# A change to a kernel

A Trainium2 kernel in raw Bass. Each change is traced through the code before it is run; then its result is given, and at the end why.

## The inputs

From the reference program:

~~~python
D_MODEL = 1024
BATCH = 1
SEQ = 256
DEPTH = 2
D_FF = 2816
CHUNK = 128
A_GROUPS = 4
A_GROUP_CH = 128
A_HALF = A_GROUPS * A_GROUP_CH
N_HEADS = 8
HEAD_DIM = 64
ATT_W = N_HEADS * HEAD_DIM
IDX_HEADS = 8
IDX_DIM = 64
TOPK_MAX = 256
Q_BLOCK = 128
ROPE_THETA = 10000.0
EPS = 1e-6
SPLIT_SIZES = (A_HALF, A_HALF, ATT_W, ATT_W, ATT_W, IDX_HEADS * IDX_DIM, IDX_DIM, IDX_HEADS, D_MODEL, D_MODEL)
SPLIT_POINTS = tuple(int(v) for v in np.cumsum(SPLIT_SIZES)[:-1])
N_IN = int(sum(SPLIT_SIZES))
N_HEADS_2 = 4
BRANCH_WIDTH = N_HEADS_2 * HEAD_DIM
N_BRANCHES = 4
RMS_EPS = 1e-6
DSW_PATTERNS = ((128, 1), (512, 4), (2048, 16))
MLA_Q_RANK = 192
MLA_KV_RANK = 128
MLA_NOPE_DIM = 64
MLA_ROPE_DIM = 32
MLA_V_DIM = 64
NSA_CMP_BLOCK = 32
NSA_CMP_STRIDE = 16
NSA_CMP_HIDDEN = 128
NSA_SEL_BLOCK = 64
NSA_TOP_N = 16
NSA_WINDOW = 512
NSA_KV_DIM = 64
NSA_FORCE_SCORE = 1e9
N_ALIBI_HEADS = 8
D_IN = sum(w for _, w in IN_SPLITS)
_drawn_inputs = setup_inputs
def setup_inputs(seed=0):
    out = dict(first_inputs(seed))
    for name, value in second_inputs(seed + 1).items():
        if name != "x":
            out[name + "_2"] = value
    return out
def setup_inputs(seed=0):
    import zlib
    import numpy as np
    out = dict(_drawn_inputs(seed))
    spreads = {}
    factors = {'b_gate': 7.769,
     'gmlp_ln_g': 4.687,
     'gmlp_ln_b': 8.0,
     'mla_q_norm_2': 8.0,
     'mla_kv_norm_2': 7.045,
     'nsa_pos_2': 4.08,
     'nsa_b1_2': 8.0,
     'nsa_b2_2': 8.0,
     'b_merge_2': 8.0}
    for name, (base, spread) in spreads.items():
        noise = np.random.default_rng([zlib.crc32(name.encode()), seed]).standard_normal(out[name].shape)
        drawn = base * np.exp(spread * noise) if base else spread * noise
        out[name] = __import__('jax').numpy.asarray(drawn.astype(out[name].dtype))
    for name, factor in factors.items():
        out[name] = (out[name] * factor).astype(out[name].dtype)
    return out
~~~

## The kernel

This version passes the check below. Parts that the changes do not touch are left out, as marked.

~~~python
from contextlib import ExitStack
import numpy as np
import concourse.bass as bass
from concourse import mybir
ALU = mybir.AluOpType
ACT = mybir.ActivationFunctionType
AX = mybir.AxisListType
F32 = mybir.dt.float32
F16 = mybir.dt.float16
BF16 = mybir.dt.bfloat16
P = 128
D = 1024
T = 256
TT = T // P
DEPTH = 2
DK = D // P
FF = 2816
FK = FF // P
EPS = 1e-6
NEG = -1e30
TAKEN = -3e38
PACK = 384
HD = 64
BW = 256
TOPK = 64
NCMP = 15
# ... lines 27 to 30 left out
STAGES = ("F0", "A0", "F1", "F2", "A1", "F3", "B0", "B1", "N2")
# ... lines 32 to 36 left out
STREAMS = {s: 2 if s == "B0" else 1 for s in STAGES}
RAW_BANK = (5, 7)
ROOT_BANK = (6, 4)
# ... lines 40 to 147 left out
def half_keys(s):
    return ([(s, n, 2) for n in range(HEAD[s])] + [(s, n, t) for t in range(TT) for n in range(HEAD[s], DK)])
def half_of(s, n, t):
    return (s, n, 2 if n < HEAD[s] else t)
def span(t):
    return slice(0, T) if t == 2 else slice(t * P, t * P + P)
# ... lines 154 to 156 left out
    at, out = 0, {}
# ... lines 158 to 176 left out
    def by(self, key):
        assert self.keys[self.n] == key, (self.sem.name, self.keys[self.n], key)
        self.n += 1
        return self.sem
    def at(self, key):
        return self.sem, self.count[key]
# ... lines 183 to 189 left out
def build(nc, x_in, w_in, par_in, gm_in, const_in, out):
    ctx = ExitStack()
    with ctx:
        def sb(name, shape, dtype=F32):
            return ctx.enter_context(nc.sbuf_tensor(name, shape, dtype))
        def signal(name, keys):
            return Signal(nc, ctx, name, keys)
# ... lines 197 to 199 left out
        xT = sb("xT", [P, DK, T])
# ... lines 201 to 205 left out
        small_eps = sb("small_eps", [P, TT])
        rcol_n = sb("rcol_n", [P, 2, TT])
        half_bias = sb("half_bias", [P, DEPTH * 6 * DK])
        ones = sb("ones", [P, P])
        eps = sb("eps", [P, 2])
        sq = sb("sq", [P, 2, T])
        acc = sb("acc", [P, T])
        diag = sb("diag", [P, T])
        rcol = sb("rcol", [P, 2, TT])
        WORK = 21200
        work = sb("work", [P, WORK])
        ps = ctx.enter_context(nc.psum_tensor("ps", [P, 8, 512], F32))
# ... lines 218 to 233 left out
        def param(name):
            a, b = PAR[name]
            return par[:, a:b]
# ... lines 237 to 294 left out
        rope_b2, _ = area(e, 4, T)
        cmp_pT, e = area(e, 4, T)
        outs, _ = area(0, DK, T)
        sq_n, e = area(16384, 2, T)
        acc_n, _ = area(e, T)
        x_landed = [ctx.enter_context(nc.semaphore(f"x_landed{i}")) for i in range(4)]
        par_landed = ctx.enter_context(nc.semaphore("par_landed"))
        ident_landed = ctx.enter_context(nc.semaphore("ident_landed"))
        con_landed = ctx.enter_context(nc.semaphore("con_landed"))
        gm_landed = ctx.enter_context(nc.semaphore("gm_landed"))
        slot_landed = [ctx.enter_context(nc.semaphore(f"slot{j}_landed")) for j in range(SLOTS)]
        written = ctx.enter_context(nc.semaphore("written"))
        def chunk_landed(c):
            return slot_landed[c % SLOTS], 16 * (c // SLOTS + 1)
        norms = STAGES
        split = signal("split", [(c, h) for c in range(NCHUNK) if SPLIT[c] for h in range(2) if SIZE[c] > HALF * h])
        done = signal("done", tile_order())
        chunk_done = signal("chunk_done", [c for c in range(NCHUNK) if LAST[c][1]])
        x_done = signal("x_done", [k for s in STAGES[1:] for k in half_keys(s)])
        half_done = signal("half_done", [(s, n) for s in STAGES[:-1] for n in range(HEAD[after(s)], DK)])
# ... lines 315 to 321 stand in the diff
        rooted = signal("rooted", by_half)
        inverted = signal("inverted", by_half)
        diag_made = signal("diag_made", by_half)
        spread = signal("spread", by_half)
        inverted_n = signal("inverted_n", ["N1"])
        diag_n = signal("diag_n", ["N1"])
        spread_n = signal("spread_n", ["N1"])
        x_normed = signal("x_normed", range(DK))
        inner = [s for s in norms if s != "N2"]
        normed = signal("normed", [(s, k, t) for s in inner for t in range(TT) for k in range(DK)])
        high = signal("high", [(s, k, t) for s in inner for t in range(TT) for k in range(DK)])
        low = signal("low", [(s, k, t) for s in inner for t in range(TT) for k in range(DK)])
        last_out = signal("last_out", range(DK))
        silu_done = signal("silu_done", [(s, j) for s in FFNS for j in range(FK)])
        hid_raw = signal("hid_raw", [(s, j) for s in FFNS for j in range(FK)])
        hid_high = signal("hid_high", [(s, j) for s in FFNS for j in range(FK)])
        hid_low = signal("hid_low", [(s, j) for s in FFNS for j in range(FK)])
        mixers = [s for s in STAGES if s in MIX_A + MIX_B]
        roped = {s: ROPED_A if s in MIX_A else ROPED_B for s in mixers}
        cos_done = signal("cos_done", [(s,) + r for s in mixers for r in roped[s]])
# ... lines 342 to 381 left out
        cmp_exps = signal("cmp_exps", MIX_B)
        cmp_probs = signal("cmp_probs", MIX_B)
        cmp_turned = signal("cmp_turned", MIX_B)
        cmp_copied = signal("cmp_copied", MIX_B)
        cmp_mixed = signal("cmp_mixed", MIX_B)
        stick_scores = signal("stick_scores", MIX_B)
        stick_z = signal("stick_z", MIX_B)
        stick_ln = signal("stick_ln", MIX_B)
        stick_sp = signal("stick_sp", MIX_B)
        stick_sums = signal("stick_sums", MIX_B)
        stick_exponent = signal("stick_exponent", MIX_B)
        stick_probs = signal("stick_probs", MIX_B)
        stick_mixed = signal("stick_mixed", MIX_B)
        merge_tanh = signal("merge_tanh", [(s, br, n) for s in MIX_B for br in range(4) for n in range(DK)])
        merged = signal("merged", [(s, br, n) for s in MIX_B for br in range(3) for n in range(DK)])
        def taken(s, tile):
            by_dve = ROPED_A if s in MIX_A else BY_DVE_B
            return (taken_dve if tile in by_dve else taken_act).at((s,) + tile)
        def layer(s):
# ... lines 401 to 406 stand in the diff
            return v.rearrange("p (o m) -> p o m", o=1).to_broadcast([P, n, v.shape[-1]])
        with nc.Block() as block:
            @block.sync
            def _(sp):
                def chunk(c):
                    if c >= SLOTS:
                        end, runs_on = LAST[c - SLOTS]
                        sp.wait_ge(*(chunk_done.at(c - SLOTS) if runs_on else done.at(end)))
                    sp.dma_start(ring[:, c % SLOTS, 0:SIZE[c]], w_in[:, START[c]:START[c + 1]]
                                 ).then_inc(slot_landed[c % SLOTS], 16)
                for i in range(4):
                    sp.dma_start(xT[:, 2 * i:2 * i + 2, :], x_in[:, 2 * i:2 * i + 2, :]).then_inc(x_landed[i], 16)
                for c in range(NCHUNK):
                    if c == 3:
                        sp.dma_start(con[:, P:NCONST], const_in[:, P:NCONST]).then_inc(con_landed, 16)
                    if c == SLOTS:
                        sp.dma_start(gm[:, :], gm_in[0]).then_inc(gm_landed, 16)
                    if c == PLACE["F2", "gate", 8][0][0]:
                        sp.wait_ge(*done.at(("A0", "out", DK - 1)))
# ... lines 426 to 443 left out
            def _(pe):
                seen = set()
                def weights(c, a, b):
                    for h in range(a // HALF, (b - 1) // HALF + 1):
                        if (c, h) not in seen:
                            seen.add((c, h))
# ... lines 450 to 453 left out
                def step(bank, key, k, kt, rhs, m=P, ends=True):
# ... lines 455 to 459 left out
                    mm = nc.tensor.matmul(bank, w_low[:, slot, a:a + m], rhs(k, 0), start=False, stop=(k == kt - 1))
                    if ends and k == kt - 1:
                        mm.then_inc(done.by(key), 1)
                    elif ends and PLACE[key][k + 1][0] != c:
                        mm.then_inc(chunk_done.by(c), 1)
                    return mm
                def tile(bank, key, kt, rhs, m=P):
                    for k in range(kt):
                        step(bank, key, k, kt, rhs, m)
                def tile_tok(bank, key, piece, t, n):
                    for k in range(DK):
                        c, a = PLACE[piece][k]
                        weights(c, a, a + n)
                        slot, at_rest = c % SLOTS, (lambda part: hP[:, k, part, t * P:t * P + P])
                        nc.tensor.matmul(bank, at_rest(0), w_high[:, slot, a:a + n], start=(k == 0), stop=False)
                        nc.tensor.matmul(bank, at_rest(0), w_low[:, slot, a:a + n], start=False, stop=False)
                        mm = nc.tensor.matmul(bank, at_rest(1), w_high[:, slot, a:a + n], start=False, stop=(k == DK - 1))
                    mm.then_inc(done.by(key), 1)
                def h_part(k, part):
                    return hP[:, k, part, :]
# ... lines 480 to 490 stand in the diff
                    nc.tensor.matmul(ps[:, ROOT_BANK[t], 0:P], ones[:, :], diag[:, span(t)], start=True, stop=True
                                     ).then_inc(spread.by((s, t)), 1)
                def first_tiles(s, keys):
                    for t in range(TT):
                        for k in range(DK):
                            pe.wait_ge(*low.at((s, k, t)))
                            for b, key in enumerate(keys):
                                behind = FIRST_LAG[b] if s == "F0" and t == 0 else 0
                                for j in range(k - behind, k - behind + 1 if k < DK - 1 else DK):
                                    if j >= 0:
                                        step(ps[:, b, span(t)], key, j, DK, lambda k, part: hP[:, k, part, span(t)], ends=(t == 1))
                            if s != "F0" and t == 0 and k == 1:
                                norm_sums(s, 1)
                            if s != "F0" and t == 0 and k == 4:
                                norm_spread(s, 1)
                def last_tiles(s, kind, kt, rhs, sums_at, spread_at):
                    nxt = after(s)
                    for n in range(HEAD[nxt], DK):
                        for k in range(kt):
                            mm = step(ps[:, n, 0:P], (s, kind, n), k, kt, lambda k, part: rhs(k, part)[:, 0:P], ends=False)
                        mm.then_inc(half_done.by((s, n)), 1)
                    i = 0
                    for n in range(HEAD[nxt], DK):
                        pe.wait_ge(*x_done.at(half_of(nxt, LATE_BANK[n], 0)))
                        for k in range(kt):
                            step(ps[:, LATE_BANK[n], 0:P], (s, kind, n), k, kt, lambda k, part: rhs(k, part)[:, P:T])
                            i += 1
                            if i == sums_at:
                                norm_sums(nxt, 0)
                            if i == spread_at:
                                norm_spread(nxt, 0)
# ... lines 522 to 545 left out
                def scores(s, u, q, k):
                    for h in range(0, 4, 2):
                        for i in range(2):
                            nc.tensor.matmul(ps[:, 4 + h + i, 0:P], q(h + i)[:, 0:P], k(h + i)[:, 0:P], start=True, stop=True)
                        for i in range(2):
                            mm = nc.tensor.matmul(ps[:, 4 + h + i, P:PACK], q(h + i)[:, P:T], k(h + i)[:, 0:T],
                                                  start=True, stop=True)
                    mm.then_inc(scores_ready.by((s, u)), 1)
                def turn(s, u):
                    pe.wait_ge(*probs_ready.at((s, u)))
                    for h in range(4):
                        for a in range(0, PACK, P):
                            mm = nc.tensor.transpose(ps[:, 4 + h, a:a + P], probs[:, h, a:a + P], const("ident"))
                    mm.then_inc(turned.by((s, u)), 1)
                def mix_values(v):
                    for h in range(4):
                        o = HD * (h % 2)
                        nc.tensor.matmul(ps[o:o + HD, 4 + h // 2, 0:T], v(0, h), probsT[:, h, 0:T], start=True, stop=False)
                        mm = nc.tensor.matmul(ps[o:o + HD, 4 + h // 2, P:T], v(1, h), probsT[:, h, T:PACK],
                                              start=False, stop=True)
                    return mm
# ... lines 567 to 569 left out
                def mixer_a(s):
# ... lines 571 to 628 left out
                    for g in range(4):
                        for t in range(TT):
                            mm = nc.tensor.matmul(ps[:, 4 + g, t * P:t * P + P], va_tok[:, t, g * P:g * P + P],
                                                  gmlp("w_s")[:, g * P:g * P + P], start=True, stop=True)
                        mm.then_inc(tokens_mixed.by((s, g)), 1)
# ... lines 634 to 646 left out
                def mixer_b(s):
# ... lines 648 to 656 left out
                    def gemm(kind, n):
# ... lines 658 to 667 left out
                        elif kind == "lat":
                            for j in range(3):
                                pe.wait_ge(*lat_squared.at((s, j)))
                            for t in range(TT):
                                ts = slice(t * P, t * P + P)
                                nc.tensor.matmul(ps[:, b, t:t + 1], lat_sq[:, 0, ts], ones[:, 0:1], start=True, stop=False)
                                nc.tensor.matmul(ps[:, b, t:t + 1], lat_sq[0:HD, 1, ts], ones[0:HD, 0:1], start=False, stop=True)
                                mm = nc.tensor.matmul(ps[:, b, 2 + t:3 + t], lat_sq[:, 2, ts], ones[:, 0:1], start=True, stop=True)
                            mm.then_inc(done.by(end), 1)
                        elif kind == "rkv":
                            pe.wait_ge(*lat_spread.at(s))
                            nc.tensor.matmul(ps[:, b, 0:T], ones[:, :], diag[:, :], start=True, stop=True
# ... lines 680 to 698 left out
                        elif kind == "hid":
                            pe.wait_ge(*blk_low.at(s))
                            for k in range(16):
                                ks = slice(k * NCMP, (k + 1) * NCMP)
                                mm = parts(ps[:, b, 0:NCMP], (s, "w1", n), k, 0, P, lambda part: blkP[:, n, part, ks], k == 0, k == 15)
                            mm.then_inc(done.by(end), 1)
# ... lines 705 to 736 left out
                    if s == "B0":
                        pe.wait_ge(*diag_n.at("N1"))
                        nc.tensor.matmul(ps[:, 5, 0:T], ones[:, :], diag[:, :], start=True, stop=True).then_inc(spread_n.by("N1"), 1)
# ... lines 740 to 779 left out
                    for h in range(4):
                        for t in range(TT):
                            a = (h // 2 * TT + t) * NCMP
                            mm = nc.tensor.matmul(ps[:, 4 + h % 2, a:a + NCMP], head(c_qkT, 0, h)[:, t * P:t * P + P],
                                                  half(k_cmpT, h), start=True, stop=True)
                    mm.then_inc(cmp_scores.by(s), 1)
                    merge(0, 6)
                    pe.wait_ge(*cmp_probs.at(s))
                    for h in range(4):
                        for t in range(TT):
                            a = (h * TT + t) * NCMP
                            mm = nc.tensor.transpose(ps[0:NCMP, 6 + h // 2, (h % 2 * TT + t) * P:(h % 2 * TT + t + 1) * P],
                                                     cmp_p[:, a:a + NCMP], const("ident"))
                    mm.then_inc(cmp_turned.by(s), 1)
                    merge(0, 7)
                    pe.wait_ge(*cmp_copied.at(s))
                    for h in range(4):
                        o = HD * (h % 2)
                        mm = nc.tensor.matmul(ps[o:o + HD, 4 + h // 2, 0:T], v_cmp[0:NCMP, :], cmp_pT[0:NCMP, h, :],
                                              start=True, stop=True)
                    mm.then_inc(cmp_mixed.by(s), 1)
# ... lines 801 to 803 left out
                    for h in range(4):
                        q, k = head(d_qkT, 0, h), head(d_qkT, 2, h)
                        nc.tensor.matmul(ps[:, 4 + h, 0:T], k[:, 0:P], q, start=True, stop=True)
                        mm = nc.tensor.matmul(ps[:, 4 + h, T:PACK], k[:, P:T], q[:, P:T], start=True, stop=True)
                    mm.then_inc(stick_scores.by(s), 1)
# ... lines 809 to 811 left out
                    for h in range(4):
# ... lines 813 to 815 left out
                        mm = nc.tensor.matmul(ps[:, 4 + h, P:T], ones[:, :], sp_h[:, T:PACK], start=False, stop=True)
                    mm.then_inc(stick_sums.by(s), 1)
# ... lines 818 to 828 left out
                    if s in ("F0", "N2"):
                        for t in range(TT) if s == "F0" else (1,):
                            norm_sums(s, t)
                        for t in range(TT) if s == "F0" else (1,):
                            norm_spread(s, t)
                    if s in FFNS:
                        ffn(s)
                    elif s in MIX_A:
                        mixer_a(s)
                    elif s in MIX_B:
                        mixer_b(s)
            @block.scalar
            def _(act):
                own = Chain(nc, ctx, act, "act_chain")
                def square(s, n, t):
                    if s == "F0":
                        act.wait_ge(x_landed[n // 2], 16)
                    else:
                        act.wait_ge(*x_done.at((s, n, t)))
# ... lines 848 to 865 stand in the diff
                    else:
                        nc.scalar.activation(rcol[:, 0, t:t + 1], sums_x, ACT.Sqrt, scale=1.0 / D, bias=eps[:, 0:1]
                                             ).then_inc(rooted.by((s, t)), 1)
                def diagonal(s, t):
                    act.wait_ge(*inverted.at((s, t)))
                    nc.scalar.activation(diag[:, span(t)], const("ident"), ACT.Copy, scale=rcol[:, 1, t:t + 1]
                                         ).then_inc(diag_made.by((s, t)), 1)
                def high_part(s, k, t):
                    act.wait_ge(*normed.at((s, k, t)))
                    nc.scalar.activation(hP[:, k, 0, span(t)], ps[:, RAW_BANK[k % 2], 0:P], ACT.Copy
                                         ).then_inc(high.by((s, k, t)), 1)
                def first_norm(s):
                    for n in range(DK):
                        square(s, n, 2)
                    root(s, 0), root(s, 1)
                    act.wait_ge(ident_landed, 16)
                    diagonal(s, 0), diagonal(s, 1)
                    for t in range(TT):
                        for k in range(DK):
                            high_part(s, k, t)
                def norm(s):
                    nc.scalar.preload_act_table(ACT.Sqrt)
# ... lines 888 to 921 left out
                    if s == "B0":
                        act.wait_ge(*inverted_n.at("N1"))
                        for t in range(TT):
                            ins = nc.scalar.activation(diag[:, span(t)], const("ident"), ACT.Copy, scale=rcol_n[:, 1, t:t + 1])
# ... lines 926 to 935 left out
                def exps(s, u, scale=1.0):
                    act.wait_ge(*shifts_ready.at((s, u)))
                    for h in range(4):
                        for t, (a, b) in enumerate(HALVES):
                            ins = nc.scalar.activation(ps[:, 4 + h, a:b], ps[:, 4 + h, a:b], ACT.Exp,
                                                       scale=scale, bias=negmax[:, t, h:h + 1], accum_out=sums[:, t, h:h + 1])
# ... lines 942 to 948 left out
                def mixer_a(s):
# ... lines 950 to 957 left out
                    def take(kind, n):
                        b = BANK_A[kind, n]
                        act.wait_ge(*done.at((s, kind, n)))
                        if kind == "wi":
                            ins = nc.scalar.activation(wi_tok[:, n, :], ps[:, b, 0:8], ACT.Copy, scale=idx_scale)
# ... lines 963 to 969 left out
                        else:
                            g = n + DK * (kind == "gb")
                            at = 2 * DK * layer(s) + g
                            ins = nc.scalar.activation(tanh_g[:, g, :], ps[:, b, 0:T], ACT.Tanh, scale=0.5,
# ... lines 974 to 1010 left out
                    nc.scalar.activation(small[:, 20:22], small[:, 13:16:2], ACT.Sqrt, bias=eps[:, 0:1]
# ... lines 1012 to 1022 left out
                def mixer_b(s):
# ... lines 1024 to 1032 left out
                    def gate(kind, n):
# ... lines 1034 to 1037 left out
                        nc.scalar.activation(sig2[:, i % 4, :], ps[:, BANK_B[kind, n], 0:T], ACT.Tanh, scale=0.5
                                             ).then_inc(gate_tanh.by((s, kind, n)), 1)
                    def latent(j, kind, rows, dst):
                        b = BANK_B[kind, 0]
                        act.wait_ge(*done.at((s, kind, 0)))
                        nc.scalar.activation(lat_sq[0:rows, (0, 2, 1)[j], :], ps[0:rows, b, 0:T], ACT.Square
                                             ).then_inc(lat_squared.by((s, j)), 1)
                        nc.scalar.activation(dst, ps[0:rows, b, 0:T], ACT.Copy, scale=latent_gain(l, j, rows)
                                             ).then_inc(lat_high.by((s, j)), 1)
                    def take(kind, n):
# ... lines 1048 to 1059 left out
                        elif kind == "bv":
                            act.wait_ge(*lat_rooted.at(s))
                            ins = nc.scalar.activation(b_v[:, n, :], ps[:, b, 0:BW], ACT.Copy, scale=lat_r[:, 2 + n:3 + n])
                        elif kind == "rkv":
                            ins = nc.scalar.activation(kv_scale, src, ACT.Copy)
                        elif kind == "lat":
                            nc.scalar.activation(lat_std[:, 0:2], ps[:, b, 0:2], ACT.Sqrt, scale=0.5, bias=eps[:, 1:2])
                            ins = nc.scalar.activation(lat_std[:, 2:4], ps[:, b, 2:4], ACT.Sqrt, scale=1.0 / P, bias=eps[:, 0:1])
                        elif kind == "cvg":
                            nc.scalar.activation(c_g[:, n, :], ps[:, b, P:140], ACT.Tanh, scale=0.5
                                                 ).then_inc(cg_tanh.by((s, n)), 1)
                            ins = nc.scalar.activation(c_vg[:, n, :], ps[:, b, 0:P], ACT.Copy)
                        elif kind == "hid":
                            ins = nc.scalar.activation(cmp_hid[:, n, :], ps[:, b, 0:NCMP], ACT.Gelu_apprx_tanh,
                                                       bias=param("b1")[:, 2 * l + n:2 * l + n + 1])
                        elif kind == "kcmp":
                            ins = nc.scalar.activation(k_cmpT, ps[:, b, 0:NCMP], ACT.Identity, bias=param("b2_k")[:, l:l + 1])
# ... lines 1077 to 1081 left out
                    def merge(br, n):
# ... lines 1083 to 1092 left out
                        nc.scalar.activation(sig2[:, p % 4, :], ps[:, b, 0:T], ACT.Tanh, scale=0.5, bias=half_bias[:, at:at + 1]
# ... lines 1094 to 1101 left out
                    for t in range(TT):
                        ins = nc.scalar.activation(diag[:, t * P:t * P + P], const("ident"), ACT.Copy, scale=lat_r[:, 2 + t:3 + t])
# ... lines 1104 to 1147 left out
                    own.link(nc.scalar.activation(ps[:, 4:8, 0:PACK], ps[:, 4:8, 0:PACK], ACT.Exp, scale=-1.0))
# ... lines 1149 to 1160 left out
                            z_parts(s, n - 1, zP, 5 + 2 * ((n - 1) % 2))
                    z_parts(s, DK - 1, zP, 7)
                act.dma_start(par[:, :], par_in).then_inc(par_landed, 16)
                act.dma_start(con[:, 0:P], const_in[:, 0:P]).then_inc(ident_landed, 16)
                nc.scalar.preload_act_table(ACT.Sqrt)
                act.wait_ge(*set_up.at("memory"))
                for s in STAGES:
                    if s == "F0":
                        first_norm(s)
                    else:
                        norm(s)
                    if s in FFNS:
                        ffn(s)
                    elif s in MIX_A:
                        mixer_a(s)
                    elif s in MIX_B:
                        mixer_b(s)
            @block.vector
            def _(dve):
                chain = Chain(nc, ctx, dve, "dve_chain")
                def add_square(s, n, t):
                    for i in range(STREAMS[s]):
                        dve.wait_ge(*squared.at((s, n, t, i)))
                        if n == 1:
                            dve.wait_ge(*squared.at((s, 0, 2, i)))
                        else:
# ... lines 1187 to 1198 stand in the diff
                def scaled(s, k, t):
                    dve.wait_ge(*spread.at((s, t)))
                    g = (both_gains if s == "B0" else param("g_" + s))[:, k:k + 1]
                    x, r = xT[:, k, span(t)], ps[:, ROOT_BANK[t], 0:P]
                    if s == "N2":
                        ins = nc.vector.scalar_tensor_tensor(outs[:, k, span(t)], x, g, r, ALU.mult, ALU.mult)
                        if t == 1:
                            ins.then_inc(last_out.by(k), 1)
                        return
                    if k >= 2:
                        dve.wait_ge(*low.at((s, k - 2, t)))
                    elif t == 1:
                        dve.wait_ge(*low.at((s, k + 6, 0)))
                    nc.vector.scalar_tensor_tensor(ps[:, RAW_BANK[k % 2], 0:P], x, g, r, ALU.mult, ALU.mult
                                                   ).then_inc(normed.by((s, k, t)), 1)
                def low_part(s, k, t):
                    if s == "N2":
                        return
                    dve.wait_ge(*high.at((s, k, t)))
                    nc.vector.tensor_tensor(hP[:, k, 1, span(t)], ps[:, RAW_BANK[k % 2], 0:P], hP[:, k, 0, span(t)], ALU.subtract
                                            ).then_inc(low.by((s, k, t)), 1)
                def row_tiles(s, t):
                    scaled(s, 0, t)
                    for k in range(1, DK):
                        scaled(s, k, t)
                        low_part(s, k - 1, t)
                    low_part(s, DK - 1, t)
# ... lines 1226 to 1228 left out
                def update(s, kind, n, t, scale):
# ... lines 1230 to 1233 left out
                    b = LATE_BANK[n] if t == 1 else n
                    y = ps[:, b, 0:T] if t == 2 else ps[:, b, 0:P]
                    nc.vector.scalar_tensor_tensor(xT[:, n, span(t)], y, scale, xT[:, n, span(t)], ALU.mult, ALU.add
                                                   ).then_inc(x_done.by((after(s), n, t)), 1)
                def ffn(s):
                    for j in range(FK):
                        b = 2 * (j % 4) + 1
                        dve.wait_ge(*done.at((s, "up", j)))
                        dve.wait_ge(*silu_done.at((s, j)))
                        nc.vector.tensor_tensor(ps[:, b, 0:T], sig[:, j % 4, :], ps[:, b, 0:T], ALU.mult
                                                ).then_inc(hid_raw.by((s, j)), 1)
                        dve.wait_ge(*hid_high.at((s, j)))
                        nc.vector.tensor_tensor(hidden[:, j, 1, :], ps[:, b, 0:T], hidden[:, j, 0, :], ALU.subtract
                                                ).then_inc(hid_low.by((s, j)), 1)
                    nxt = after(s)
                    for n in range(6):
                        update(s, "down", n, 2, 0.5)
                        if n:
                            add_square(nxt, n, 2)
# ... lines 1253 to 1258 stand in the diff
                    add_square(nxt, 6, 1)
                    for k in range(1, 6):
                        scaled(nxt, k, 0)
                        low_part(nxt, k - 1, 0)
# ... lines 1263 to 1268 stand in the diff
                    row_tiles(nxt, 1)
                def updates_out(s, scale):
                    nxt = after(s)
                    for n in range(4):
                        update(s, "out", n, 2, scale)
                    for n in range(1, 4):
                        add_square(nxt, n, 2)
                    for n in range(4, 7):
# ... lines 1277 to 1282 stand in the diff
                    update(s, "out", 5, 1, scale)
                    add_square(nxt, 5, 1)
                    scaled(nxt, 0, 0)
                    update(s, "out", 6, 1, scale)
                    add_square(nxt, 6, 1)
                    for k in range(1, 3):
# ... lines 1289 to 1295 stand in the diff
                    for k in range(6, DK):
                        scaled(nxt, k, 0)
                        low_part(nxt, k - 1, 0)
                    low_part(nxt, DK - 1, 0)
                    row_tiles(nxt, 1)
                def rotate(s, t, rows, bank, cos, sin, product):
                    dve.wait_ge(*swapped.at((s,) + t))
                    nc.vector.tensor_tensor(product, ps[rows, bank, 0:T], cos, ALU.mult).then_inc(cos_done.by((s,) + t), 1)
                    nc.vector.tensor_tensor(ps[rows, bank, T:2 * T], ps[rows, bank, T:2 * T], sin, ALU.mult
                                            ).then_inc(turned_done.by((s,) + t), 1)
                    dve.wait_ge(*cos_done.at((s,) + t))
                    dve.wait_ge(*turned_done.at((s,) + t))
                def biggest(s, u):
                    p = ps[:, 4:8, 0:PACK]
                    nc.vector.reduce_max(negmax[:, 0, :], p[:, :, 0:P], AX.X, negate=True)
                    nc.vector.reduce_max(negmax[:, 1, :], p[:, :, P:PACK], AX.X, negate=True).then_inc(shifts_ready.by((s, u)), 1)
                def shifts(s, u, scale, bias):
                    p = ps[:, 4:8, 0:PACK]
                    dve.wait_ge(*scores_ready.at((s, u)))
                    chain.link(nc.vector.scalar_tensor_tensor(p, p, scale, bias, ALU.mult, ALU.add))
# ... lines 1316 to 1328 left out
                def mixer_a(s):
                    def rope(kind, n):
                        r, b = ROPED_A.index((kind, n)) % 4, BANK_A[kind, n]
                        rotate(s, (kind, n), slice(0, P), b, const("cos64"), const("sin64"), rope_a[:, r, :])
                        nc.vector.tensor_tensor(rot[:, ROT[kind] + n, :], ps[:, b, T:2 * T], rope_a[:, r, :], ALU.add
                                                ).then_inc(taken_dve.by((s, kind, n)), 1)
                    def head_score(h):
                        dve.wait_ge(*relu_done.at((s, h)))
                        for t, (a, b) in enumerate(HALVES):
# ... lines 1338 to 1341 left out
                            nc.vector.scalar_tensor_tensor(
                                (score if h == 7 else ps[:, 7, :])[:, a:b], relu[:, h % 4, a:b], wi_tok[:, t, h:h + 1],
                                (ps[:, 7, :] if h else const("causal"))[:, a:b], ALU.mult, ALU.add
# ... lines 1345 to 1355 left out
                    def shifts_a(u):
# ... lines 1357 to 1359 left out
                        chain.link(nc.vector.scalar_tensor_tensor(p, wide(keyset, 4), -NEG, p, ALU.mult, ALU.add))
# ... lines 1361 to 1399 left out
                    for t in range(TT):
# ... lines 1401 to 1404 left out
                        nc.vector.tensor_tensor(v, v, gmlp("ln_b"), ALU.add).then_inc(v_normed.by((s, t)), 1)
                        if t == 0:
                            y_parts(1)
                    for g in range(4):
                        dve.wait_ge(*tokens_mixed.at((s, g)))
                        m = ps[:, 4 + g, 0:T].rearrange("p (c t) -> p c t", c=TT)
                        chain.link(nc.vector.tensor_tensor(m, m, wide(gmlp("b_s")[:, g * P:g * P + P], TT), ALU.add))
# ... lines 1412 to 1416 left out
                    for n in range(DK):
# ... lines 1418 to 1420 left out
                        nc.vector.scalar_tensor_tensor(ps[:, b, 0:T], tanh_g[:, n, :], 1.0, ps[:, b, 0:T], ALU.add, ALU.mult)
                        dve.wait_ge(*done.at((s, "pb", n)))
                        dve.wait_ge(*taken(s, ("gb", n)))
                        chain.link(nc.vector.scalar_tensor_tensor(gated[:, n % 2, :], tanh_g[:, DK + n, :], 1.0,
                                                                  ps[:, b + 1, 0:T], ALU.add, ALU.mult))
                        nc.vector.tensor_tensor(ps[:, b, 0:T], gated[:, n % 2, :], ps[:, b, 0:T], ALU.add
# ... lines 1427 to 1431 left out
                def mixer_b(s):
                    l = layer(s)
                    cos32, sin32 = const("cos32")[HD:P, :], const("sin32")[HD:P, :]
                    scale = HD ** -0.5
# ... lines 1436 to 1442 left out
                    def rope(h):
                        b = BANK_B["bq", h]
                        rotate(s, ("bq", h), slice(HD, P), b, cos32, sin32, rope_b2[HD:P, h, :])
                        nc.vector.tensor_tensor(b_qT[HD:P, h, :], ps[HD:P, b, T:2 * T], rope_b2[HD:P, h, :], ALU.add
                                                ).then_inc(taken_dve.by((s, "bq", h)), 1)
                    def gate(kind, n):
                        i, b = GATES_B.index((kind, n)), BANK_B[kind, n]
                        dve.wait_ge(*gate_tanh.at((s, kind, n)))
                        nc.vector.scalar_tensor_tensor(gateT[:, 2 * "abcd".index(kind[0]) + n, :], sig2[:, i % 4, :], 1.0,
                                                       ps[:, b, 0:T], ALU.add, ALU.mult).then_inc(taken_dve.by((s, kind, n)), 1)
                    def blocks():
# ... lines 1454 to 1456 left out
                        for n in range(2):
                            r = slice(HD * n, HD * n + HD)
                            src = ps[r, b, 0:T].rearrange("p (n k) -> p k n", k=16)
                            for odd in range(2):
                                pos = param("pos")[r, 32 * l + odd:32 * l + 32:2].rearrange("p (k o) -> p k o", o=1)
                                for later in range(2):
                                    ks = slice(8 * later, 8 * later + 8)
                                    ins = nc.vector.tensor_tensor(
                                        by_pair[HD * odd:HD * odd + HD, n, ks, :], src[:, odd::2, later:later + NCMP],
                                        pos[:, ks, :].to_broadcast([HD, 8, NCMP]), ALU.add)
# ... lines 1467 to 1476 left out
                    def merge(br, n):
# ... lines 1478 to 1481 left out
                        ins = nc.vector.scalar_tensor_tensor(ps[:, b, 0:T] if br else z2[:, n, :], sig2[:, p % 4, :], 1.0,
                                                             ps[:, b, 0:T], ALU.add, ALU.mult)
# ... lines 1484 to 1488 left out
                        ins = nc.vector.tensor_tensor(z2[:, n, :] if br < 3 else ps[:, b, 0:T], z2[:, n, :], ps[:, b, 0:T], ALU.add)
# ... lines 1490 to 1502 left out
                    if s == "B0":
# ... lines 1504 to 1506 left out
                        for k in range(DK):
                            nc.vector.scalar_tensor_tensor(xT[:, k, :], xT[:, k, :], param("g_N1")[:, k:k + 1], ps[:, 5, 0:T],
# ... lines 1509 to 1519 left out
                    nc.vector.tensor_tensor(b_kT[HD:P, :, :], four(ps[HD:P, b, T:2 * T]), four(rope_b2[HD:P, 3, :]), ALU.add
# ... lines 1521 to 1523 left out
                    shifts(s, "a", scale, alibi_a)
# ... lines 1525 to 1527 left out
                    chain.link(nc.vector.tensor_scalar(c_g, c_g, 1.0, 0.5, ALU.add, ALU.mult))
# ... lines 1529 to 1532 left out
                    shifts(s, "s", scale, alibi_c)
# ... lines 1534 to 1549 left out
                    shifts(s, "w", scale, alibi_c)
# ... lines 1551 to 1555 left out
                    nc.vector.tensor_tensor(y_sum, ps[:, 4:6, 0:T], y_sum, ALU.add).then_inc(mixed_taken.by((s, "w")), 1)
                    gate("dg", 1)
                    dve.wait_ge(*scores_ready.at((s, "b")))
                    for t, (a, e) in enumerate(HALVES):
                        ins = nc.vector.scalar_tensor_tensor(ps[:, 4:8, a:e], ps[:, 4:8, a:e], lat_r[:, t:t + 1],
                                                             wide(causal[:, a:e], 4), ALU.mult, ALU.add)
# ... lines 1562 to 1564 left out
                    nc.vector.tensor_tensor(v_cmp[0:NCMP, :], ps[0:NCMP, BANK_B["vcmp", 0], 0:HD],
                                            param("b2_v")[0:NCMP, HD * l:HD * l + HD], ALU.add
# ... lines 1567 to 1576 left out
                    for odd in range(2):
                        ins = nc.vector.scalar_tensor_tensor(
                            cp[:, odd::2, :], ps[:, 4 + odd, 0:4 * NCMP].rearrange("p (h n) -> p h n", h=2), scale,
                            al[:, odd::2, :], ALU.mult, ALU.add)
# ... lines 1581 to 1583 left out
                    nc.vector.tensor_tensor(c8, c8, over_blocks(cmp_m), ALU.add).then_inc(cmp_shifted.by(s), 1)
# ... lines 1585 to 1594 left out
                    chain.link(nc.vector.tensor_tensor(ps[:, 4:6, 0:T], ps[:, 4:6, 0:T], y_sum, ALU.add))
# ... lines 1596 to 1599 left out
                    chain.link(nc.vector.scalar_tensor_tensor(probs, ps[:, 4:8, 0:PACK], scale, before, ALU.mult, ALU.add))
                    nc.vector.scalar_tensor_tensor(ps[:, 4:8, 0:PACK], probs, -1.0, probs, ALU.mult, ALU.max).then_inc(stick_z.by(s), 1)
                    merge(1, 2), merge(1, 3), merge(1, 4)
                    dve.wait_ge(*stick_ln.at(s))
                    nc.vector.scalar_tensor_tensor(stick_log, probs, 0.0, ps[:, 4:8, 0:PACK], ALU.max, ALU.add
                                                   ).then_inc(stick_sp.by(s), 1)
                    merge(1, 5), merge(1, 6), merge(1, 7)
                    dve.wait_ge(*stick_sums.at(s))
                    nc.vector.tensor_tensor(ps[:, 4:8, 0:PACK], probs, ps[:, 4:8, 0:PACK], ALU.subtract
                                            ).then_inc(stick_exponent.by(s), 1)
                    merge(2, 0), merge(2, 1), merge(2, 2)
                    dve.wait_ge(*stick_mixed.at(s))
                    gated_y(3)
                    y_parts(3)
                    for p in range(19, 24):
                        merge(p // DK, p % DK)
                    for n in range(DK):
                        merge(3, n)
                        z_parts(n)
                    updates_out(s, 0.25)
# ... lines 1620 to 1626 stand in the diff
                a = PAR["b_gate"][0]
                nc.vector.tensor_scalar(half_bias[:, :], par[:, a:a + DEPTH * 6 * DK], 0.5, None, ALU.mult
                                        ).then_inc(halved.by("bias"), 1)
                dve.wait_ge(ident_landed, 16)
                for s in STAGES:
                    if s == "F0":
                        first_norm(s)
                    if s == "A0":
                        dve.wait_ge(con_landed, 16)
                    if s in FFNS:
                        ffn(s)
                    elif s in MIX_A:
                        mixer_a(s)
                    elif s in MIX_B:
                        mixer_b(s)
def rope_tables(half, apart):
    if half == HD // 2:
        inv = np.float32(10000.0) ** (-np.arange(0, 2 * half, 2, dtype=np.float32) / np.float32(2 * half))
    else:
# ... lines 1646 to 1648 left out
    cos, sin = np.ones((2 * apart, T)), np.zeros((2 * apart, T))
    cos[:half], cos[apart:apart + half], sin[:half], sin[apart:apart + half] = c, c, -s, s
    return np.tile(cos, (P // (2 * apart), 1)), np.tile(sin, (P // (2 * apart), 1))
def constants():
# ... lines 1653 to 1677 left out
    put("before", np.where(np.concatenate([strict, np.ones((P, P)), strict], axis=1) > 0, 0.0, NEG))
# ... lines 1679 to 1697 left out
    s, w, at = MIX_A[l], a["w_in"][l], 0
# ... lines 1699 to 1713 left out
    w, at, cols = a["w_in_2"][l], 0, {}
# ... lines 1715 to 1754 left out
        for k, (c, at) in enumerate(PLACE[key]):
# ... lines 1756 to 1772 left out
def kernel(**inputs):
# ... lines 1774 to 1786 left out
    return got.transpose(1, 0, 2).reshape(D, T).T.reshape(1, T, D)
~~~

## The check

Each version is built for the chip and then run in the instruction-level simulator with its race detector on. The run must end, and the outputs must be finite and agree with the reference within bounds. A version can fail by a data race, a semaphore race, a deadlock, NaN or inf, wrong values, a read of memory that it has not written, or a refusal by the build. The simulator fills memory that was never written with NaN and refuses most reads of bytes that still belong to an earlier tile.

## Change 1, to the kernel above

~~~diff
--- before.py
+++ after.py
@@ -315,7 +315,7 @@
         set_up = signal("set_up", ["memory"])
         halved = signal("halved", ["bias"])
         squared = signal("squared", [k + (i,) for s in norms for k in half_keys(s) for i in range(STREAMS[s])])
-        summed = signal("summed", [k + (i,) for s in norms for k in half_keys(s) if 0 < k[1] < DK - 1 for i in range(STREAMS[s])])
+        summed = signal("summed", [k + (i,) for s in norms for k in half_keys(s) if k[1] > 0 for i in range(STREAMS[s])])
         by_half = [(s, t) for s in norms for t in range(TT)]
         stat_done = signal("stat_done", by_half)
         offset = signal("offset", [("B0", t) for t in range(TT)])
@@ -401,6 +401,10 @@
             return int(s[1])
         def latent_gain(l, j, rows):
             return param("g_kv")[:, l:l + 1] if j == 1 else param("g_q")[0:rows, 2 * l + j // 2:2 * l + j // 2 + 1]
+        def last_square(s, t, i):
+            if t == 2:
+                return ps[:, ROOT_BANK[0], T:2 * T]
+            return ps[:, ROOT_BANK[t], T + P * i:T + P * i + P]
         def head(v, base, h):
             return v[HD * (h % 2):HD * (h % 2) + HD, base + h // 2, :]
         def wide(v, n):
@@ -480,11 +484,9 @@
                 def norm_sums(s, t):
                     b = ROOT_BANK[t]
                     for i in range(STREAMS[s]):
-                        pe.wait_ge(*summed.at(half_of(s, DK - 2, t) + (i,)))
-                        pe.wait_ge(*squared.at(half_of(s, DK - 1, t) + (i,)))
-                        a, q = (acc, sq) if i == 0 else (acc_n, sq_n)
-                        nc.tensor.matmul(ps[:, b, T + i:T + i + 1], a[:, span(t)], ones[:, 0:1], start=True, stop=False)
-                        mm = nc.tensor.matmul(ps[:, b, T + i:T + i + 1], q[:, 1, span(t)], ones[:, 0:1], start=False, stop=True)
+                        pe.wait_ge(*summed.at(half_of(s, DK - 1, t) + (i,)))
+                        a = acc_n if i else acc
+                        mm = nc.tensor.matmul(ps[:, b, P + i:P + i + 1], a[:, span(t)], ones[:, 0:1], start=True, stop=True)
                     mm.then_inc(stat_done.by((s, t)), 1)
                 def norm_spread(s, t):
                     pe.wait_ge(*diag_made.at((s, t)))
@@ -848,18 +850,21 @@
                     for i in range(STREAMS[s]):
                         if n >= 3:
                             act.wait_ge(*summed.at(half_of(s, n - 2, t) + (i,)))
+                        if n == DK - 1:
+                            out = last_square(s, t, i)
+                        else:
+                            out = (sq_n if i else sq)[:, n % 2, span(t)] if n else ps[:, 0, i * T:i * T + T]
                         if i == 0:
-                            ins = nc.scalar.activation(sq[:, n % 2, span(t)] if n else ps[:, 0, 0:T], xT[:, n, span(t)], ACT.Square)
+                            ins = nc.scalar.activation(out, xT[:, n, span(t)], ACT.Square)
                         else:
-                            ins = nc.scalar.activation(sq_n[:, n % 2, span(t)] if n else ps[:, 0, T:2 * T], xT[:, n, span(t)],
-                                                       ACT.Square, scale=param("g_N1")[:, n:n + 1])
+                            ins = nc.scalar.activation(out, xT[:, n, span(t)], ACT.Square, scale=param("g_N1")[:, n:n + 1])
                         ins.then_inc(squared.by((s, n, t, i)), 1)
                 def root(s, t):
                     act.wait_ge(*stat_done.at((s, t)))
-                    sums_x = ps[:, ROOT_BANK[t], T:T + 1]
+                    sums_x = ps[:, ROOT_BANK[t], P:P + 1]
                     if s == "B0":
                         act.wait_ge(*offset.at((s, t)))
-                        nc.scalar.activation(rcol[:, 0, t:t + 1], ps[:, ROOT_BANK[t], T + 1:T + 2], ACT.Sqrt, scale=1.0 / D,
+                        nc.scalar.activation(rcol[:, 0, t:t + 1], ps[:, ROOT_BANK[t], P + 1:P + 2], ACT.Sqrt, scale=1.0 / D,
                                              bias=small_eps[:, t:t + 1])
                         nc.scalar.activation(rcol_n[:, 0, t:t + 1], sums_x, ACT.Sqrt, scale=1.0 / D, bias=eps[:, 0:1]
                                              ).then_inc(rooted.by((s, t)), 1)
@@ -1187,12 +1192,15 @@
                             dve.wait_ge(*summed.at(half_of(s, n - 1, t) + (i,)))
                         a, q = (acc, sq) if i == 0 else (acc_n, sq_n)
                         so_far = ps[:, 0, i * T + span(t).start:i * T + span(t).stop]
-                        nc.vector.tensor_tensor(a[:, span(t)] if n == DK - 2 else so_far, q[:, n % 2, span(t)], so_far, ALU.add
-                                                ).then_inc(summed.by((s, n, t, i)), 1)
+                        if n < DK - 1:
+                            ins = nc.vector.tensor_tensor(a[:, span(t)] if n == DK - 2 else so_far, q[:, n % 2, span(t)], so_far, ALU.add)
+                        else:
+                            ins = nc.vector.tensor_tensor(a[:, span(t)], last_square(s, t, i), a[:, span(t)], ALU.add)
+                        ins.then_inc(summed.by((s, n, t, i)), 1)
                 def invert(s, t):
                     if s == "B0":
                         dve.wait_ge(*stat_done.at((s, t)))
-                        nc.vector.tensor_scalar(small_eps[:, t:t + 1], ps[:, ROOT_BANK[t], T:T + 1], EPS / D, EPS * EPS,
+                        nc.vector.tensor_scalar(small_eps[:, t:t + 1], ps[:, ROOT_BANK[t], P:P + 1], EPS / D, EPS * EPS,
                                                 ALU.mult, ALU.add).then_inc(offset.by((s, t)), 1)
                     dve.wait_ge(*rooted.at((s, t)))
                     nc.vector.reciprocal(rcol[:, 1, t:t + 1], rcol[:, 0, t:t + 1]).then_inc(inverted.by((s, t)), 1)
@@ -1253,6 +1261,7 @@
                     update(s, "down", 6, 0, 0.5)
                     add_square(nxt, 6, 0)
                     update(s, "down", 7, 0, 0.5)
+                    add_square(nxt, 7, 0)
                     invert(nxt, 0)
                     scaled(nxt, 0, 0)
                     update(s, "down", 6, 1, 0.5)
@@ -1263,6 +1272,7 @@
                     update(s, "down", 7, 1, 0.5)
                     scaled(nxt, 6, 0)
                     low_part(nxt, 5, 0)
+                    add_square(nxt, 7, 1)
                     scaled(nxt, 7, 0)
                     low_part(nxt, 6, 0), low_part(nxt, 7, 0)
                     invert(nxt, 1)
@@ -1277,6 +1287,7 @@
                         update(s, "out", n, 0, scale)
                         add_square(nxt, n, 0)
                     update(s, "out", 7, 0, scale)
+                    add_square(nxt, 7, 0)
                     update(s, "out", 4, 1, scale)
                     add_square(nxt, 4, 1)
                     invert(nxt, 0)
@@ -1289,7 +1300,10 @@
                         scaled(nxt, k, 0)
                         low_part(nxt, k - 1, 0)
                     update(s, "out", 7, 1, scale)
-                    for k in range(3, 6):
+                    scaled(nxt, 3, 0)
+                    low_part(nxt, 2, 0)
+                    add_square(nxt, 7, 1)
+                    for k in range(4, 6):
                         scaled(nxt, k, 0)
                         low_part(nxt, k - 1, 0)
                     invert(nxt, 1)
@@ -1620,7 +1634,7 @@
                 nc.vector.memset(ones[:, :], 1.0)
                 nc.vector.memset(eps[:, 0:1], EPS)
                 nc.vector.memset(eps[:, 1:2], 96 * EPS).then_inc(set_up.by("memory"), 1)
-                for n in range(1, DK - 1):
+                for n in range(1, DK):
                     add_square("F0", n, 2)
                 dve.wait_ge(par_landed, 16)
                 nc.vector.tensor_tensor(both_gains[:, :], param("g_N1"), param("g_B0"), ALU.mult)
~~~

### Trace

1. Hunks in order.
   - `summed` gains keys with n = 7 (`k[1] > 0`).
   - New `last_square`: ps bank `ROOT_BANK[0]` = 6, columns 256:512, for t == 2. Otherwise bank 6 (t=0) or 4 (t=1), columns 256+128i to 384+128i.
   - `norm_sums`: one matmul per stream from `acc`/`acc_n`, into column P+i = 128+i; it waits on `summed` of n = 7.
   - `square`: n = 7 goes to `last_square` in PSUM instead of `sq[:, 1]`.
   - `root`: reads columns 128 and 129.
   - `add_square`: for n = 7, adds `last_square` to `acc` in place.
   - `invert`: reads column 128.
   - `ffn` and `updates_out`: new `add_square(nxt, 7, 0)` and `add_square(nxt, 7, 1)`.
   - Setup loop for F0 runs n = 1..7.

2. Key order of `summed`. `by` asserts the order of keys. From the update calls, HEAD is 6 for a stage after `ffn` and 4 for one after `updates_out`; F0 adds whole tiles.
   - `half_keys` after `ffn` gives (1..5, 2), (6,0), (7,0), (6,1), (7,1). The calls are 1..5, then 6,0; 7,0; 6,1; 7,1.
   - After `updates_out`: (1..3, 2), then 4..7 for t=0, then 4..7 for t=1. The calls are 4,0; 5,0; 6,0; 7,0; 4,1; 5,1; 6,1; 7,1.
   - F0: 1..7 with t = 2.
   - Streams are innermost in both the list and the loop. The assertion holds.

3. Operand legality and values. The new `tensor_tensor` has one PSUM input (`last_square`) and one SBUF input (`acc`), output in SBUF, all F32. The Trainium skill's PSUM page allows VectorE at most one tensor input from PSUM, so this is legal. Widths are 256 for t = 2 and 128 otherwise. `acc` is written at n = 6, and `dve.wait_ge(*summed.at(half_of(s, n - 1, t) + (i,)))` orders n = 7 behind it. The sum is now all eight squares, contracted with `ones` by one start/stop matmul. With i = 1 a second `start=True` in the bank clears only bits, and no later matmul accumulates on column 128. The values are right.

4. Is bank 6 free when ACT writes `last_square` for t = 0? `square` waits `x_done.at((s, 7, 0))`. That cumulative semaphore counts `update(s, ..., 6, 0)` before 7,0, so DVE has read the old y tile of bank 6 by then. For t = 1, x_done of (7,1) comes after all late updates, so a late tile in bank 4, if LATE_BANK names it, has been read. LATE_BANK itself is left out; `last_tiles` waits x_done before it reuses a bank. The printed lines close this part.

5. Does the spread collide with the sums? `norm_spread` writes columns 0:128 after `diag_made`, which follows `inverted`, which follows `rooted`. Columns 128 and 129 have been read by then. Closed.

6. Deadlock over the moved adds. In `ffn`, DVE runs `update 7,1`, `scaled 6`, `low_part 5`, `add_square 7,1`, `scaled 7`. PE, in `first_tiles` at k == 1, now waits `summed` (7,1). DVE reaches it needing only low parts up to 5, whose inputs are `spread` for t=0 and ACT's `high`, with nothing from PE after k = 1. ACT's `square(7,1)` must stand before `high_part(7,0)` in `norm`; those lines are left out and settle nothing here. In `updates_out` it must stand before `high_part(4,0)`, also unseen. For t = 0, `add_square(7,0)` precedes `update(4,1)` and needs only `square(7,0)`. No cycle is visible.

7. Bank 0 and first tiles. PE writes bank 0 once `low(0,0)` is up. The last read of `so_far` is n = 6, t = 1, which DVE issues before the first low part. `add_square(7,1)` touches bank 4 and SBUF only, so it does not meet that write. This explains the choice of PSUM home for the last square.

8. Now stage B0, where `STREAMS` is 2. Trip n = 7, t = 0. ACT issues:
   - i = 0: `activation(out, xT[:, 7, 0:128], ACT.Square)` into bank 6, columns 256:384, then `squared` rises for (B0,7,0,0).
   - i = 1: into bank 6, columns 384:512. Its only further wait is `summed.at(half_of(s, 5, t) + (1,))`, an older event.

   DVE, in `add_square`, for i = 0 waits `squared.at((s, n, t, 0))` and `summed` of (6,0,0), then reads bank 6, columns 256:384. Does anything hold this read until ACT's i = 1 write has finished? DVE waits for squared (…,1) only in the next trip of its loop. Does ACT's i = 1 write wait for DVE's i = 0 add? No; `summed` of (7,0,0) is nowhere in `square`. So an ACT write and a DVE read of bank 6, on all 128 partitions, are unordered.

9. Are disjoint columns enough? The Trainium skill on PSUM says two engines on one bank and quadrant collide even at disjoint columns, that hardware does not arbitrate, and that PSUM must be guarded by bank × quadrant. They are not enough. As to timing, i = 1 is queued directly behind i = 0 on ACT, and DVE's wait is released at the completion of i = 0, so overlap is likely as well as unordered.

10. Does the older arrangement for n = 0 share this pattern? There both squares of tile 0 go to bank 0 (columns 0 and T). DVE's first add waits `squared` of (1, i=0), an SBUF write after both tile-0 squares in ACT's strict FIFO, and `squared` is one cumulative semaphore. So ACT's bank 0 writes precede DVE's first read. The n = 7 case lacks such a later square.

11. A second instance. In `norm_sums("B0", 0)`, PE waits `summed` of (7,0,0) and immediately issues the i = 0 matmul, writing bank 6, column 128. Meanwhile DVE's add for i = 1 reads bank 6, columns 384:512. PE's wait for (7,0,1) comes only before the i = 1 matmul. A PE write against a DVE read of one bank, again unordered. Formerly both operands were `acc`/`sq` in SBUF, so bank 6 had PE alone at this point. The same pair repeats in bank 4 for t = 1.

12. Single-stream stages. With STREAMS 1, ACT's write is complete before DVE's read (`squared`), and DVE's read before PE's matmul (`summed` of 7). `root` then waits `stat_done`. F0, A0, F1, F2, A1 and F3 stay clean; F0's bank 6 write of 256 columns has no other user.

13. Weighing. Arithmetic, key order and operands hold, and no deadlock shows. Entering B0, the two-stream case puts ACT's second square beside DVE's first read in bank 6, then PE's first sum beside DVE's second read. Both are same-bank accesses by different engines with no ordering wait. The first is met earliest. The forecast is a PSUM bank conflict, reported as a data race at the norm of B0; the remaining doubt is whether the detector treats disjoint columns of one bank as a conflict.

Verdict before the run: it fails with a data race (chance of passing: 12 in 100).

### Result

The version failed with a data race.

~~~text
PsumBankConflict: PSUM bank conflict (core 0): DVE READ(ps) and the earlier Activation WRITE(ps) both use PSUM bank 6, partitions 0-31, and nothing orders them: the earlier instruction is Activation instruction #622 and engine DVE is only synchronized with Activation instructions through #621.
Prior Instruction I-19536 : ACT Activation wait:S[summed]>=66 out=[dt.float32@ps_set+3456:[[4096, 128], [1, 128]]] in=[dt.float32@xT_set+1792:[[2048, 128], [1, 128]], 0, dt.float32@par_set+79:[[380, 128], [1, 1]], 0] func=ActivationFunctionType.Square  update:S[squared]++1
Current Instruction I-22194 : DVE TensorTensor wait:S[summed]>=67 out=[dt.float32@acc_set:[[256, 128], [1, 128]]] in=[dt.float32@ps_set+3328:[[4096, 128], [1, 128]], dt.float32@acc_set:[[256, 128], [1, 128]]] op=AluOpType.add  update:S[summed]++1
~~~

## Trying a fix

Step 8 found this: Activation #622 writes B0's second last square at `ps_set+3456` (bank 6, column 384), while DVE reads the first at 3328 (column 256), synchronized only through #621. Step 11's PE write beside DVE's second read is the same slip. Each reader must wait for the last stream.

~~~diff
--- before.py
+++ after.py
@@ -485,5 +485,5 @@
                     b = ROOT_BANK[t]
                     for i in range(STREAMS[s]):
-                        pe.wait_ge(*summed.at(half_of(s, DK - 1, t) + (i,)))
+                        pe.wait_ge(*summed.at(half_of(s, DK - 1, t) + (STREAMS[s] - 1,)))
                         a = acc_n if i else acc
                         mm = nc.tensor.matmul(ps[:, b, P + i:P + i + 1], a[:, span(t)], ones[:, 0:1], start=True, stop=True)
@@ -1186,5 +1186,5 @@
                 def add_square(s, n, t):
                     for i in range(STREAMS[s]):
-                        dve.wait_ge(*squared.at((s, n, t, i)))
+                        dve.wait_ge(*squared.at((s, n, t, STREAMS[s] - 1 if n == DK - 1 else i)))
                         if n == 1:
                             dve.wait_ge(*squared.at((s, 0, 2, i)))
~~~

DVE now reads the last squares only after ACT has written both, and PE writes the sums only after DVE has read both, in bank 6 and bank 4. No increment moves, so the counts stand. ACT's second square needs only `summed` of n = 5, so the stronger wait closes no cycle. What remains is a later fault at t = 1 or after B0 that depends on left-out lines, such as `LATE_BANK`; a pass is likely. Chance of passing: 87 in 100.

The patched version passed the check.

The patched version passes, in the simulator only; it was not run on a chip. The patch cures the fault; the overlap it gives up lay in shared banks. Neither hunk was tested alone. The first try's "Each reader must wait" is loose for step 11, where PE writes the bank. Its forecast "needs only `summed` of n = 5" is false: `square` also waits for `x_done`. `LATE_BANK` was named as an unprinted risk.

## Why change 1 failed

The deciding rule, in the message and in the Trainium skill's PSUM page, is that two engines may not use one bank and quadrant unordered, disjoint columns included. Before the change tile 7's squares went to `sq` and `sq_n` in SBUF.

A chip would be exposed: the skill page measures collisions between ScalarE writes and VectorE reads, with error status and mostly wrong data for the reader. This kernel on a chip was not run.

The trace in hindsight. The forecast was right. Step 8 decided it.

Step 12 is false in "has no other user": DVE's n = 7 add reads F0's bank 6 columns, and `norm_sums` later writes column 128 of that bank; `squared` and `summed` order both.

Step 11's second fault is real by the code, though no message shows it; the patched version removes it through the `norm_sums` wait.

Step 13's doubt about disjoint columns is settled: the checker counts them as a conflict. Step 6 left the place of `square` in `norm` open on unprinted lines, and step 4 claims too much in "The printed lines close this part": whether a late tile could sit in bank 6 depends on `LATE_BANK`, which is not printed; the patched version, which keeps those lines, meets no deadlock or conflict there in the simulator.

To carry over. When per-stream buffers move from SBUF into one PSUM bank, check every pair of accesses to it by different engines in one quadrant, across streams too: one of the two must be ordered after the other, even where columns are disjoint. Waiting for the last stream's write before the first read, and for its read before the next engine's write, is one way; the other order, or separate banks or quadrants, would also satisfy the rule.
